# A change to a kernel

A Trainium2 kernel in raw Bass. Each change is traced through the code before it is run; then its result is given, and at the end why.

## The inputs

From the reference program:

~~~python
D_MODEL = 1024
BATCH = 1
SEQ = 1024
DEPTH = 1
DEC_BATCH = 1
DEC_SEQ = 64
PAST_LEN = 512
CHUNK = 64
HEAD_DIM = 64
A_HEADS = 8
A_KV = 2
IDX_HEADS = 4
IDX_DIM = 64
TOPK_MAX = 256
Q_BLOCK = 128
B_HEADS = 8
B_KV = 2
WINDOW = 128
W_CHUNKS = WINDOW // CHUNK
A_WIDTH = A_HEADS * HEAD_DIM
B_WIDTH = B_HEADS * HEAD_DIM
N_BUCKETS = 32
MAX_DISTANCE = 1024
EPS = 1e-6
NEG = -1e30
COL_NAMES = ('a_q', 'a_k', 'a_v', 'a_z', 'i_q', 'i_k', 'i_w', 'b_q', 'b_k', 'b_v', 'b_z', 'g_a', 'g_b')
COL_SIZES = (A_WIDTH, A_KV * HEAD_DIM, A_KV * HEAD_DIM, A_WIDTH, IDX_HEADS * IDX_DIM, IDX_DIM, IDX_HEADS,
             B_WIDTH, B_KV * HEAD_DIM, B_KV * HEAD_DIM, B_WIDTH, D_MODEL, D_MODEL)
IN_WIDTH = sum(COL_SIZES)
kernel_name = 'hybrid_dsa_swa_stream_step'
_drawn_inputs = setup_inputs
def setup_inputs(seed: int = 0) -> dict:
    key = jax.random.key(seed)
    ks = jax.random.split(key, 22)
    f32 = jnp.float32
    def nrm(k, shape, s=1.0):
        return s * jax.random.normal(k, shape, f32)
    wc = min(WINDOW, PAST_LEN)
    return {
        'x_prompt': nrm(ks[0], (BATCH, SEQ, D_MODEL)),
        'x_sample': nrm(ks[1], (DEC_BATCH, DEC_SEQ, D_MODEL)),
        'cache_a_k': nrm(ks[2], (DEPTH, DEC_BATCH, PAST_LEN, A_KV, HEAD_DIM)),
        'cache_a_v': nrm(ks[3], (DEPTH, DEC_BATCH, PAST_LEN, A_KV, HEAD_DIM)),
        'cache_a_ik': nrm(ks[4], (DEPTH, DEC_BATCH, PAST_LEN, IDX_DIM)),
        'cache_b_k': nrm(ks[5], (DEPTH, DEC_BATCH, wc, B_KV, HEAD_DIM)),
        'cache_b_v': nrm(ks[6], (DEPTH, DEC_BATCH, wc, B_KV, HEAD_DIM)),
        'c_prompt': nrm(ks[7], (BATCH, D_MODEL)),
        'c_sample': nrm(ks[8], (DEC_BATCH, D_MODEL)),
        'norm_g': 1.0 + nrm(ks[9], (DEPTH, D_MODEL), 0.05),
        'w_ada': nrm(ks[10], (DEPTH, D_MODEL, 3 * D_MODEL), 0.5 * D_MODEL ** -0.5),
        'b_ada': nrm(ks[11], (DEPTH, 3 * D_MODEL), 0.01),
        'w_in': nrm(ks[12], (DEPTH, D_MODEL, IN_WIDTH), D_MODEL ** -0.5),
        'a_q_norm': 1.0 + nrm(ks[13], (DEPTH, HEAD_DIM), 0.05),
        'a_k_norm': 1.0 + nrm(ks[14], (DEPTH, HEAD_DIM), 0.05),
        'b_q_norm': 1.0 + nrm(ks[15], (DEPTH, HEAD_DIM), 0.05),
        'b_k_norm': 1.0 + nrm(ks[16], (DEPTH, HEAD_DIM), 0.05),
        'b_sinks': nrm(ks[17], (DEPTH, B_HEADS)),
        'rel_bias': nrm(ks[18], (N_BUCKETS, A_HEADS + B_HEADS), 0.5),
        'w_oa': nrm(ks[19], (DEPTH, A_WIDTH, D_MODEL), A_WIDTH ** -0.5),
        'w_ob': nrm(ks[20], (DEPTH, B_WIDTH, D_MODEL), B_WIDTH ** -0.5),
        'w_out': nrm(ks[21], (DEPTH, D_MODEL, D_MODEL), D_MODEL ** -0.5),
    }
def setup_inputs(seed=0):
    import zlib
    import numpy as np
    out = dict(_drawn_inputs(seed))
    spreads = {}
    factors = {'cache_a_k': 5.068,
     'cache_a_v': 3.998,
     'cache_a_ik': 4.492,
     'b_ada': 4.099,
     'a_q_norm': 8.0,
     'b_q_norm': 43.38,
     'b_sinks': 64.0,
     'rel_bias': 6.302}
    for name, (base, spread) in spreads.items():
        noise = np.random.default_rng([zlib.crc32(name.encode()), seed]).standard_normal(out[name].shape)
        drawn = base * np.exp(spread * noise) if base else spread * noise
        out[name] = jnp.asarray(drawn.astype(out[name].dtype))
    for name, factor in factors.items():
        out[name] = (out[name] * factor).astype(out[name].dtype)
    return out
~~~

## The kernel

This version passes the check below. Parts that the changes do not touch are left out, as marked.

~~~python
import concourse.bass as bass
from concourse import mybir
from contextlib import ExitStack
F32 = mybir.dt.float32
F32R = mybir.dt.float32r
BF16 = mybir.dt.bfloat16
I32 = mybir.dt.int32
ALU = mybir.AluOpType
ACT = mybir.ActivationFunctionType
AX = mybir.AxisListType
D = 1024
KD = D // 128
SEQ, DEC, PAST, WIN = 1024, 64, 512, 128
TOK = SEQ + DEC
NT = SEQ // 128 + 1
SAMPLE = NT - 1
HD = 64
CHUNK = 64
IDX_W = 4 * HD + HD + 4
NAT_W = 1536
CW = 512
GROUPS = [(0, 384), (384, 384), (768, 320)]
NEG_BIG = 1e30
TAKEN = -3.0e38
KSEL, KSEL_S = 256, (PAST + DEC) // 4
BIAS_L = 1151
EPS = 1e-6
SBUF0 = 16512
def rows_of(t):
    return DEC if t == SAMPLE else 128
def keys_of(t):
    return PAST + DEC if t == SAMPLE else 128 * (t + 1)
def keys_b(t):
    return WIN + DEC if t == SAMPLE else (128 if t == 0 else 256)
def build_program(nc, t):
    ctx = ExitStack()
    with ctx:
        def at(name, shape, dt, offset):
            return nc.alloc_sbuf_tensor_at(name, shape, dt, offset=SBUF0 + offset)
        def sem(name):
            return ctx.enter_context(nc.semaphore(name))
        PS = ctx.enter_context(nc.psum_tensor("PS", [128, 8, 512], F32))
        def bank(b):
            return PS[:, b, :]
        HH = at("HH", [128, KD, TOK], F32R, 0)
        HL = at("HL", [128, KD, TOK], F32R, 34816)
        WB = 69632
        WH = [at(f"WH{i}", [128, KD, CW], F32R, WB + 32768 * i) for i in range(2)]
        WL = [at(f"WL{i}", [128, KD, CW], F32R, WB + 32768 * i + 16384) for i in range(2)]
        RAW = at("RAW", [128, 4, CW], F32, WB + 65536)
        XB = WB + 65536 + 8192
        XT = at("XT", [128, KD, TOK], F32, XB)
        IQT = at("IQT", [128, 4, TOK], F32R, XB)
        IKT = at("IKT", [128, 2, SEQ], F32R, XB + 17408)
        IKTS = at("IKTS", [128, 2, PAST + DEC], F32R, XB + 25600)
        STG2 = at("STG2", [128, 2, CW], F32, XB + 30208)
        STG = at("STG", [128, 3, CW], F32, XB)
        ZS = at("ZS", [128, 2, 384], F32, XB + 6144)
        ZC = at("ZC", [128, 2, 384], F32, XB + 9216)
        MASK = at("MASK", [128, 5184], BF16, XB + 24448)
        SCB = XB + 34816
        SC = at("SC", [128, 4800], F32, SCB)
        SM = SCB + 19200
        XNAT = [at(f"XN{i}", [128, D], F32, WB + 4096 * i) for i in range(8)] + \
               [at("XN8", [128, D], F32, WB + 32768)]
        WADA = [[at(f"WADA{f}_{k}", [128, D], F32, 34816 * (k // 4) + 17408 * f + 4096 * (k % 4)) for k in range(KD)]
                for f in range(2)]
        ONEH = at("ONEH", [32, BIAS_L], F32, WB + 32768 + 24576)
        BV = at("BV", [16, BIAS_L], F32, SCB + 12288)
        IRAW = at("IRAW", [128, KD, IDX_W], F32, SCB)
        SQJ = at("SQJ", [128, D], F32, WB + 32768 + 4096)
        SQA = at("SQA", [128, D], F32, WB + 32768 + 8192)
        MROW = at("MROW", [128, 2, 256], F32, WB + 32768 + 12288)
        WGATE = [at(f"WGATE{i}", [128, D], F32, XB + 12288 + 4096 * i) for i in range(2)]
        GSB = at("GSB", [128, D // 4], F32, XB + 20480)
        off = [SM]
        def small(name, shape, dt=F32):
            n = 1
            for s in shape[1:]:
                n *= s
            n *= 2 if dt == BF16 else 4
            h = at(name, shape, dt, off[0])
            off[0] += (n + 31) // 32 * 32
            return h
        IDF = small("IDF", [128, 128])
        IDR = small("IDR", [128, 128], F32R)
        IDB = small("IDB", [128, 128], BF16)
        GAM = small("GAM", [128, 4, HD])
        SINK = small("SINK", [128, 8])
        NSINK = small("NSINK", [128, 8])
        CS = small("CS", [128, KD, 2])
        CG = small("CG", [128, KD, 2])
        CSIL = small("CSIL", [128, KD, 32])
        ONE = small("ONE", [1, 32])
        NG = small("NG", [128, KD])
        BADA = small("BADA", [128, 24])
        RELB = small("RELB", [32, 16])
        MOD = small("MOD", [128, 16, 2])
        SCL = small("SCL", [128, KD, 2])
        SS = small("SS", [128, NT])
        RV = at("RV", [128, NT], F32, WB + 32768 + 14336)
        RI = at("RI", [128, NT], I32, WB + 32768 + 14336 + 64)
        RT = at("RT", [128, NT], F32, WB + 32768 + 14336 + 128)
        RY = small("RY", [128, NT])
        IW = small("IW", [128, NT, 4])
        M8 = small("M8", [128, 2, 8])
        NM = small("NM", [128, 2, 8])
        DEN = small("DEN", [128, 2, 8])
        ES = small("ES", [128, 2, 8])
        SD = small("SD", [128, 8])
        RDEN = small("RDEN", [128, 2, 8])
        IN2 = [at(f"IN{i}", [128, 6, 2, HD], F32R, off[0] + 3072 * i) for i in range(2)]
        NIDX = at("NIDX", [128, 2, IDX_W], F32, off[0] + 6144)
        CIK = at("CIK", [128, 4, HD], F32, off[0] + 6144 + 2624)
        SSQ = at("SSQ", [128, NT * 20], F32, off[0] + 9792)
        RVQ = at("RVQ", [128, NT * 20], F32, off[0])
        RIQ = at("RIQ", [128, NT * 20], I32, off[0] + 768)
        RTQ = at("RTQ", [128, NT * 20], F32, off[0] + 1536)
        RYQ = at("RYQ", [128, NT * 20], F32, XB + 23552)
        assert SBUF0 + off[0] + 9792 + 720 <= 229344, off[0]
        BTA = at("BTA", [128, 8, 1024], F32, 0)
        BTB = at("BTB", [128, 8, 256], F32, 32768)
        KTA = at("KTA", [128, 2, 2, SEQ], F32R, 40960)
        KTAS = at("KTAS", [128, 2, 2, PAST + DEC], F32R, 57344)
        QKV = at("QKV", [128, 2, NAT_W], F32, WB)
        QS = at("QS", [128, 16, 2, HD], F32R, WB + 12288)
        KS = at("KS", [128, 4, 4, HD], F32R, WB + 20480)
        QT = [at("QT0", [128, 16, 128], F32R, WB + 24576), at("QT1", [128, 16, 128], F32R, WB + 65536)]
        BT0 = at("BT0", [128, 8, 128], F32, WB + 65536)
        VA0 = at("VA0", [128, 128], F32, SCB + 18432)
        KTB = at("KTB", [128, 2, 2, SEQ], F32R, 102400)
        KTBS = at("KTBS", [128, 2, 2, WIN + DEC], F32R, 118784)
        VA = at("VA", [128, 8, 128], F32, 121856)
        VAS = at("VAS", [128, 5, 128], F32, 125952)
        VB = at("VB", [128, 8, 128], F32, 128512)
        VBS = at("VBS", [128, 2, 128], F32, 132608)
        XNB = at("XNB", [128, 20, HD], F32, XB + 8192)
        XG = at("XG", [128, 20, HD], F32, XB + 13312)
        LG = [at("LG0", [128, 1024], F32, XB), at("LG1", [128, 1024], F32, XB + 4096)]
        PB = [at("PB0", [128, 1024], F32, SCB), at("PB1", [128, 1024], F32, SCB + 4096), at("PB2", [128, 1024], F32, off[0] + 4096)]
        RB = at("RB", [128, 4, 128], F32, 67584)
        RDT = at("RDT", [8, 2, 128], F32, 133632)
        PT = [at("PT0", [128, 1024], F32, SCB + 8192), at("PT1", [128, 1024], F32, SCB + 12288),
              at("PT2", [128, 1024], F32, XB + 18432)]
        KSC = at("KSC", [128, 2, 4, HD], F32R, SCB + 16384)
        ATS = at("ATS", [128, 2, 4, 128], F32, off[0])
        CK = at("CK", [128, 5, 128], F32, off[0] + 8192)
        ZH = at("ZH", [128, KD, TOK], F32R, 0)
        ZL = at("ZL", [128, KD, TOK], F32R, 34816)
        MH = at("MH", [128, KD, TOK], F32R, 69632)
        ML = at("ML", [128, KD, TOK], F32R, 104448)
        ZST = [at(f"ZST{g}", [128, KD, GROUPS[g][1]], F32, (WB, WB + 12288, 122880)[g]) for g in range(3)]
        WOH = [at("WOH0", [128, KD, 128], F32R, 135168), at("WOH1", [128, KD, 128], F32R, XB)]
        WOL = [at("WOL0", [128, KD, 128], F32R, 139264), at("WOL1", [128, KD, 128], F32R, XB + 4096)]
        ORAW = at("ORAW", [128, 2, KD, 128], F32, XB + 8192)
        GT = at("GT", [128, 3, 2, 384], F32, XB + 16384)
        TM = at("TM", [128, 2, 3, 384], F32, XB + 25600)
        GATE = at("GATE", [128, 2, D], F32, SCB)
        YW = 256
        NYC = D // YW
        UH = [at("UH0", [128, KD, YW], F32R, SCB + 8192)] + \
             [at(f"UH{i}", [128, KD, YW], F32R, 16384 * (i - 1)) for i in range(1, NYC)]
        UL = [at("UL0", [128, KD, YW], F32R, off[0])] + \
             [at(f"UL{i}", [128, KD, YW], F32R, 16384 * (i - 1) + 8192) for i in range(1, NYC)]
        UQ = [at("UQ0", [128, 2, YW], F32, SCB + 16384), at("UQ1", [128, 2, YW], F32, off[0] + 8192)]
        URAW = [at(f"URAW{i}", [128, KD, YW], F32, XB + 8192 * i) for i in range(2)]
        XR = at("XR", [128, 3, YW], F32, 57344)
        YT = at("YT", [128, 3, YW], F32, 57344 + 3072)
        YO = at("YO", [128, 3, YW], F32, 57344 + 6144)
        snat = nc.dram_tensor("snat", [TOK, NAT_W], F32).ap()
        gz = nc.dram_tensor("gz", [3 * D, TOK], F32).ap()
        rdd = nc.dram_tensor("rdd", [2 * NT, 8, 128], F32).ap()
        attd = nc.dram_tensor("attd", [D, TOK], F32).ap()
        btad = nc.dram_tensor("btad", [128, 8, 1024], F32).ap()
        btbd = nc.dram_tensor("btbd", [128, 8, 256], F32).ap()
        bvd = nc.dram_tensor("bvd", [16, BIAS_L], F32).ap()
        gated = nc.dram_tensor("gated", [2, D], F32).ap()
# ... lines 178 to 233 left out
        kvc_in = sem("kvc_in")
        rest_in = sem("rest_in")
        bta_in = sem("bta_in")
        zt_in = sem("zt_in")
        qkv_in = [sem(f"qkv_in{i}") for i in range(2)]
        rms_ready = sem("rms_ready")
        xg_ready = sem("xg_ready")
# ... lines 241 to 248 left out
        min_done = sem("min_done")
        exp_done = sem("exp_done")
        tr_pe = sem("tr_pe")
        tev_dve = sem("tev_dve")
        tev_act = sem("tev_act")
        pv_pe = sem("pv_pe")
        sink_sum = sem("sink_sum")
        sink_act = sem("sink_act")
        rden_done = sem("rden_done")
        rdd_out = sem("rdd_out")
        rb_in = sem("rb_in")
        zr_done = sem("zr_done")
        att_done = sem("att_done")
# ... lines 262 to 283 left out
        SOFF = {}
        o = 0
        for tt in range(2, NT):
            SOFF[tt] = o
            o += keys_of(tt)
        MOFF = {}
        o = 0
        for tt in range(NT):
            MOFF[tt] = o
            o += keys_of(tt)
        PARTS = [(0, 128), (128, 512), (512, TOK)]
        SQ_ACT = (1, 3, 4, 5, 6, 7)
        HORDER = [(f, part) for f in range(2) for part in range(3)]
        W_HI = {4: 8, 5: 12}
        GK = KD + 1
        def tcols(tt):
            return slice(128 * tt, 128 * tt + rows_of(tt))
        CHUNKS = [("idx", 0, IDX_W)]
# ... lines 302 to 304 left out
        NCH = len(CHUNKS)
        PIECES = []
# ... lines 307 to 311 left out
        NP = len(PIECES)
        PEND = [len([1 for c, _, _ in PIECES if c <= e]) for e in range(NCH)]
        ZP = [p for p, (c, j, w) in enumerate(PIECES) if w[0] == "z"]
        GATE_AT = {ZP[j]: j for j in range(GK)}
        NAT0 = 4
        STG_Q = [p - NT for p in range(NP)]
        NST = [len([q for q in STG_Q if q >= 0 and q % 3 == i]) for i in range(3)]
        W_FIRST = 4
        def ibank(i):
            return (0, 1, 4, 5)[i] if i < NAT0 else 0
        def pbank(p):
            return (1, 1, 1, 1, 1, 0, 1, 0, 1)[p] if p < NT else (p - 7) % 4
        ITEMS = NT + PAST // 128
        EARLY_ROUNDS = 8
        SCORED = [tt for tt in range(2, NT)]
        SHEADS = [(tt, h) for tt in SCORED for h in range(4)]
        HEADS = [4 * (i % 2) + i // 2 for i in range(8)]
        UNITS = [(tt, br, h) for tt in range(NT) for br in range(2) for h in HEADS]
        NU = len(UNITS)
        OPROJ = [(0, 0), (0, 1), (1, 0), (1, 1), (0, 2), (1, 2)] + [(j, g) for j in range(2, KD) for g in range(3)]
        def unit_keys(u):
            tt, br, _ = UNITS[u]
            return keys_b(tt) if br else keys_of(tt)
        S0, S1 = -23, NU + 9
        TP = {s: [] for s in range(S0, S1)}
        for s in range(S0, S1):
            if 0 <= s - 2 < NU:
                for j in range((unit_keys(s - 2) + 511) // 512):
                    TP[s].append(("P", s - 2, j))
        for tt in range(NT):
            base = 16 * (tt - 1)
            for j in range(4):
                TP[base + 9 + j].append(("Q", tt, j))
            for j in range(2):
                TP[base + 13 + j].append(("K", tt, j))
        for i in range(5):
            TP[16 * (2 + i) + 6].append(("C", i, 0))
        for g in range(2 * NT):
            TP[8 * g + 10].append(("R", g, 0))
        TQ = [(s, x) for s in range(S0, S1) for x in TP[s]]
        TIDX = {x: q for q, (_, x) in enumerate(TQ)}
        EARLY_T = 4
        assert all(TQ[n][1] == ("Q", 0, n) for n in range(EARLY_T))
        PREP0 = {16 * (tt - 1): tt for tt in range(NT)}
        CACHE_STEP = {16 * (2 + i): i for i in range(5)}
        LOAD_AT, NORM_AT, SPLIT_AT = -7, -5, 2
        RB_AT = {8 * g + 11: g for g in range(2 * NT)}
        FIN_AT = {8 * g + 12: g for g in range(2 * NT)}
        ZR_AT, OUT_AT = ({8 * g + (d if g < 2 * NT - 1 else e): g for g in range(2 * NT)} for d, e in ((15, 13), (16, 14)))
        def prep(s, after):
            return PREP0.get(s - after)
        def k_stores(tt):
            return tt + 1 + (tt >= SAMPLE - 1) + (tt >= SAMPLE)
        EV = []
        for q, (_, x) in enumerate(TQ):
            if x[0] == "P" and unit_keys(x[1]) > 512:
                EV.append("SV"[x[2]])
            else:
                EV.append("V" if EV.count("V") <= EV.count("S") else "S")
        def evacs(q):
            return EV[:q + 1].count("V"), EV[:q + 1].count("S")
        def wait_evacs(eng, q):
            v, a = evacs(q)
            if v:
                eng.wait_ge(tev_dve, v)
            if a:
                eng.wait_ge(tev_act, a)
        def wait_evac(eng, q):
            eng.wait_ge(tev_dve if EV[q] == "V" else tev_act, evacs(q)[EV[q] == "S"])
        def last_t(u):
            return TIDX[("P", u, (unit_keys(u) + 511) // 512 - 1)]
        def t_evac(eng, copy, x, done):
            q = TIDX[x]
            eng.wait_ge(tr_pe, q + 1)
            src = bank(4 + q % 2).rearrange("p (b n) -> p b n", b=4)
            if x[0] == "P":
                u, j = x[1], x[2]
                r, nk = rows_of(UNITS[u][0]), unit_keys(u) - 512 * j
                full, part = min(4, nk // 128), nk % 128 if nk < 512 else 0
                dst = PT[u % 3][:, 512 * j:512 * (j + 1)].rearrange("p (b n) -> p b n", b=4)
                if u >= 3:
                    eng.wait_ge(pv_pe, (u - 3) // 2 + 1)
                if full:
                    last = copy(dst[:, 0:full, 0:r], src[:, 0:full, 0:r])
                if part:
                    last = copy(dst[0:part, full, 0:r], src[0:part, full, 0:r])
            elif x[0] == "Q":
                if x[1] == 1:
                    eng.wait_ge(min_done, 8)
                if x[1] >= 2:
                    eng.wait_ge(qk_pe, 16 * (x[1] - 1))
                r = rows_of(x[1])
                last = copy(QT[x[1] % 2][:, 4 * x[2]:4 * x[2] + 4, 0:r], src[:, :, 0:r])
            elif x[0] == "R":
                g, r = x[1], rows_of(x[1] // 2)
                if g >= 2:
                    eng.wait_ge(rdd_out, 16 * (g - 1))
                last = copy(RDT[:, g % 2, 0:r], src[0:8, 0, 0:r])
            else:
                if x[0] == "C":
                    dst = KTAS[:, :, :, 128 * x[1]:128 * (x[1] + 1)] if x[1] < 4 else KTBS[:, :, :, 0:WIN]
                elif x[1] == SAMPLE:
                    dst = KTBS[:, :, :, WIN:WIN + DEC] if x[2] else KTAS[:, :, :, PAST:PAST + DEC]
                else:
                    dst = (KTB if x[2] else KTA)[:, :, :, tcols(x[1])]
                r = rows_of(x[1]) if x[0] == "K" else 128
                last = copy(dst, bank(4 + q % 2).rearrange("p (a b n) -> p a b n", a=2, b=2)[:, :, :, 0:r])
            last.then_inc(done, 1)
        def rsqrt_chain(link, out, ss, v, i, tmp, scale):
            link(nc.vector.tensor_scalar(v, ss, scale, EPS, ALU.mult, ALU.add))
            link(nc.vector.tensor_scalar(i, v.bitcast(I32), 1, None, ALU.arith_shift_right))
            link(nc.vector.tensor_scalar(i, i, -1.0, float(0x5F3759DF), ALU.mult, ALU.add))
            for step in range(3):
                y = out if step else i.bitcast(F32)
                link(nc.vector.tensor_tensor(tmp, y, y, ALU.mult))
                link(nc.vector.tensor_tensor(tmp, tmp, v, ALU.mult))
                link(nc.vector.tensor_scalar(tmp, tmp, -0.5, 1.5, ALU.mult, ALU.add))
                link(nc.vector.tensor_tensor(out, y, tmp, ALU.mult))
        def token_scale(eng, k, a, b):
            for m0, m1, j in ((a, min(b, SEQ), 0), (SEQ, b, 1)):
                if m0 < m1:
                    x = XT[:, k, m0:m1]
                    if eng is nc.vector:
                        last = nc.vector.tensor_scalar(x, x, SCL[:, k, j:j + 1], MOD[:, k, j:j + 1], ALU.mult, ALU.add)
                    else:
                        last = nc.scalar.activation(x, x, ACT.Identity, scale=SCL[:, k, j:j + 1], bias=MOD[:, k, j:j + 1])
            return last
        w_all_v = t["w_all"].rearrange("(k p) n -> p k n", p=128)
        N_SMALL, N_LATE = 3, 4
        block = ctx.enter_context(nc.Block())
        @block.sync
        def _(sp):
            def raw_load(n):
                c, k = n // KD, n % KD
                if c >= NCH:
                    return
                if n >= KD + 4:
                    sp.wait_ge(lo_done, n - 3)
                _, c0, cw = CHUNKS[c]
                sp.dma_start(RAW[:, n % 4, 0:cw], w_all_v[:, k, c0:c0 + cw]).then_inc(raw_in[n % 4], 16)
            def iraw_load(f):
                sp.dma_start(IRAW[:, 4 * f:4 * f + 4, :], w_all_v[:, 4 * f:4 * f + 4, 0:IDX_W]).then_inc(iraw_in[f], 16)
            def wada_load(f, k):
                sp.dma_start(WADA[f][k][:].rearrange("p (t c) -> p t c", t=2),
                             t["w_ada"][128 * k:128 * (k + 1), 0:2 * D].rearrange("p (t c) -> p t c", t=2)[:, :, 512 * f:512 * (f + 1)]
                             ).then_inc(wada_in[f][k], 16)
            def wgate_load(k):
                if k >= GK:
                    return
                if k >= 2:
                    sp.wait_ge(wgate_pe, k - 1)
                if k < KD:
                    sp.dma_start(WGATE[k % 2][:], t["w_ada"][128 * k:128 * (k + 1), 2 * D:3 * D]).then_inc(wgate_in[k % 2], 16)
                else:
                    sp.dma_start(WGATE[k % 2][0:1, :], t["bada_gate"]).then_inc(wgate_in[k % 2], 16)
            def xn_load(tt):
                src = t["x_sample"] if tt == SAMPLE else t["x_prompt"][tcols(tt), :]
                sp.dma_start(XNAT[tt][0:rows_of(tt), :], src).then_inc(x_in[tt], 16)
# ... lines 470 to 494 left out
            for i in range(ITEMS):
# ... lines 496 to 501 left out
                if 0 <= j < NT:
                    sp.wait_ge(nat_copied, j + 1)
                    sp.dma_start(snat[tcols(j), 0:CW], STG2[0:rows_of(j), j % 2, :]).then_inc(stg2_out[j % 2], 16)
                if i < 4:
                    raw_load(2 * KD + i)
# ... lines 507 to 509 left out
            for p, (c, j, w) in enumerate(PIECES):
# ... lines 511 to 519 left out
                if w[0] == "nat":
                    r = rows_of(j)
                    sp.dma_start(snat[tcols(j), CW * (c - 1):CW * c], STG[0:r, q % 3, :]).then_inc(stg_out[q % 3], 16)
                else:
                    b = 4 * (c - 4) + w[1]
                    g0, gn = GROUPS[w[2]]
                    sp.dma_start(gz[128 * b:128 * (b + 1), g0:g0 + gn], STG[:, q % 3, 0:gn]).then_inc(stg_out[q % 3], 16)
                if j < KD:
                    raw_load(KD * (c + 1) + j + 4)
# ... lines 529 to 536 left out
                if c == NCH - 1 and j == 0:
# ... lines 538 to 542 left out
                    for tt in range(2):
                        sp.dma_start(QKV[:, tt, :], snat[tcols(tt), :]).then_inc(qkv_in[tt], 16)
                    for dst, src in ((t["pa_v"], snat[0:SEQ, 640:768]), (t["sa_v"], snat[SEQ:TOK, 640:768]),
                                     (t["pb_v"], snat[SEQ - WIN:SEQ, 1408:1536]),
# ... lines 547 to 556 left out
                if c == NCH - 1 and j == 8:
                    sp.wait_ge(xn4_ready, 1)
                    sp.dma_start(t["pa_k"][tcols(0), :], XNB[:, 8:10, :]).then_inc(k_out, 16)
            sp.wait_ge(piece_pe, NP)
            vp = snat[0:SEQ, :].rearrange("(n p) c -> p n c", p=128)
# ... lines 562 to 575 left out
            def o_load(j):
                if j >= KD:
                    return
                if j >= 2:
                    sp.wait_ge(ow_lo, j - 1)
                sp.dma_start(ORAW[:, j % 2, :, :], wo_v[:, :, 128 * j:128 * (j + 1)]).then_inc(oraw_in[j % 2], 16)
            def z_load(g):
                for i in range(2):
                    sp.wait_ge(att_out[i], 16 * min(3 * (g + 1), NT))
                g0, gn = GROUPS[g]
                sp.dma_start(ZST[g][:], att_v[:, :, g0:g0 + gn]).then_inc(z_in[g], 16)
            def g_load(i):
                j, g = OPROJ[i]
                g0, gn = GROUPS[g]
                for b in range(2):
                    sp.dma_start(GT[:, (i + 2) % 3, b, 0:gn], gz[D * (1 + b) + 128 * j:D * (1 + b) + 128 * (j + 1), g0:g0 + gn]).then_inc(g_in[i % 3], 16)
            def early_loads():
                sp.wait_ge(qs_lo, NT)
                sp.wait_ge(tr_pe, TIDX[("K", SAMPLE, 1)] + 1)
                sp.wait_ge(k_out, 16 * k_stores(SAMPLE))
                sp.wait_ge(xn4_ready, NT)
                z_load(0)
                z_load(1)
                for j in range(2):
                    o_load(j)
            for s in range(S0, S1):
                if s == NU - 14:
                    early_loads()
                if s == NU + 1:
                    sp.wait_ge(exp_done, NU)
                    g_load(0)
                if s == 13:
                    sp.dma_start(BTA[:, :, 0:768], btad[:, :, 0:768]).then_inc(bta_in, 16)
                tt = prep(s, LOAD_AT)
                if tt is not None and tt >= 2:
                    sp.wait_ge(xg_ready, tt - 1)
                    sp.dma_start(QKV[0:rows_of(tt), tt % 2, :], snat[tcols(tt), :]).then_inc(qkv_in[tt % 2], 16)
                if s % 8 == 1 and 9 <= s < NU + 8:
                    g = s // 8 - 1
                    r = rows_of(g // 2)
                    if g >= 2:
                        sp.wait_ge(att_out[g % 2], 16 * (g // 2))
                    sp.dma_start(ATS[:, g % 2, :, 0:r],
                                 gz[512 * (g % 2):512 * (g % 2) + 512, tcols(g // 2)].rearrange("(b p) n -> p b n", p=128)).then_inc(zt_in, 16)
                if s in RB_AT:
                    g = RB_AT[s]
                    r = rows_of(g // 2)
                    wait_evac(sp, TIDX[("R", g, 0)])
                    sp.dma_start(rdd[g, :, 0:r], RDT[:, g % 2, 0:r]).then_inc(rdd_out, 16)
                if s - 1 in RB_AT:
                    g = RB_AT[s - 1]
                    r = rows_of(g // 2)
                    sp.wait_ge(rdd_out, 16 * (g + 1))
                    if g >= 1:
                        sp.wait_ge(zr_done, g)
                    for kv in range(2):
                        sp.dma_start(RB[HD * kv:HD * (kv + 1), :, 0:r],
                                     bass.AP(rdd.tensor, 1024 * g + 512 * kv, [[0, HD], [128, 4], [1, r]])).then_inc(rb_in, 16)
                tt = prep(s, SPLIT_AT)
                if tt is not None:
                    r = rows_of(tt)
                    if tt >= 1:
                        sp.wait_ge(xn4_ready, tt + 1)
                        dst = t["sa_k"] if tt == SAMPLE else t["pa_k"][tcols(tt), :]
                        sp.dma_start(dst, XNB[0:r, 8:10, :]).then_inc(k_out, 16)
                    if tt == SAMPLE:
                        sp.dma_start(t["sb_k"][WIN - DEC:WIN, :], XNB[0:r, 18:20, :]).then_inc(k_out, 16)
                    if tt == SAMPLE - 1:
                        sp.dma_start(t["pb_k"], XNB[0:r, 18:20, :]).then_inc(k_out, 16)
                if s in OUT_AT:
                    g = OUT_AT[s]
                    tt, br = g // 2, g % 2
                    sp.wait_ge(zr_done, g + 1)
                    sp.dma_start(attd[512 * br:512 * (br + 1), tcols(tt)].rearrange("(b p) n -> p b n", p=128),
                                 ATS[:, g % 2, :, 0:rows_of(tt)]).then_inc(att_out[g % 2], 16)
            z_load(2)
# ... lines 652 to 669 left out
            def u_load(c):
                if c >= 3:
                    sp.wait_ge(u_lo, KD * (c - 1))
                sp.dma_start(URAW[c % 2][:], wout_v[:, :, YW * c:YW * (c + 1)]).then_inc(uraw_in[c % 2], 16)
            def x_load(i):
                if i >= NYC * NT:
                    return
                c, tt = i // NT, i % NT
                if i >= 3:
                    sp.wait_ge(y_add, i - 2)
                src = t["x_sample"] if tt == SAMPLE else t["x_prompt"][tcols(tt), :]
                sp.dma_start(XR[0:rows_of(tt), i % 3, :], src[:, YW * c:YW * (c + 1)]).then_inc(xr_in[i % 3], 16)
# ... lines 682 to 699 left out
        def u_low(pool, c):
            for k in range(KD):
                pool.wait_ge(u_hi, KD * c + k + 1)
                nc.gpsimd.tensor_tensor(UL[c][:, k, :], URAW[c % 2][:, k, :], UH[c][:, k, :].bitcast(F32), ALU.subtract).then_inc(u_lo, 1)
        @block.gpsimd
        def _(pool):
            def w_lo(n):
                c, k = n // KD, n % KD
                if c >= NCH:
                    return
                cw = CHUNKS[c][2]
                pool.wait_ge(hi_done, n + 1)
                raw = RAW[:, n % 4, 0:cw] if c else IRAW[:, k, :]
                nc.gpsimd.tensor_tensor(WL[c % 2][:, k, 0:cw], raw,
                                        WH[c % 2][:, k, 0:cw].bitcast(F32), ALU.subtract).then_inc(lo_done, 1)
# ... lines 715 to 750 left out
            def wo_low(j):
                pool.wait_ge(ow_hi, j + 1)
                nc.gpsimd.tensor_tensor(WOL[j % 2][:], ORAW[:, j % 2, :, :], WOH[j % 2][:].bitcast(F32), ALU.subtract).then_inc(ow_lo, 1)
# ... lines 754 to 835 left out
        def _(act):
# ... lines 837 to 864 left out
            def idx_out(i):
                r = rows_of(i)
                act.wait_ge(idx_pe, i + 1)
                if i >= 2:
                    act.wait_ge(ik_out[i % 2], 16 * (i // 2))
                    act.wait_ge(idx_lo, i - 1)
                nc.scalar.activation(NIDX[0:r, i % 2, :], bank(ibank(i))[0:r, 0:IDX_W], ACT.Copy).then_inc(idx_evac, 1)
# ... lines 872 to 893 left out
            def relus(tt):
                for h in range(4):
                    n = SHEADS.index((tt, h))
                    r, nk = rows_of(tt), keys_of(tt)
                    act.wait_ge(score_pe, n + 1)
                    v = PS[0:r, 4 + 2 * (n % 2):6 + 2 * (n % 2), :].rearrange("p b n -> p (b n)")[:, 0:nk]
                    nc.scalar.activation(v, v, ACT.Relu, scale=HD ** -0.5 * 0.5).then_inc(relu_done, 1)
# ... lines 901 to 946 left out
            def bias_table(j):
                if j < 4:
                    cols, dst, first = slice(256 * j, 256 * j + 256), btad, 127 + 256 * j
                else:
                    cols, dst, first = slice(0, 256), btbd, 8 * BIAS_L + 895
                act.wait_ge(bvd_out, 16)
                nc.scalar.dma_start(dst[:, :, cols].rearrange("p h j -> h p j"),
                                    bass.AP(bvd.tensor, first, [[BIAS_L, 8], [-1, 128], [1, 256]])).then_inc(bias_out, 16)
# ... lines 955 to 982 left out
            def attention_high(g, half):
                g0, gn = GROUPS[g]
                act.wait_ge(z_in[g], 16)
                ks = slice(4 * half, 4 * half + 4)
                nc.scalar.activation(ZH[:, ks, g0:g0 + gn], ZST[g][:, ks, :], ACT.Copy).then_inc(az_hi, 1)
            for s in range(S0, S1):
# ... lines 989 to 991 left out
                if s == 32:
                    act.wait_ge(rest_in, 96)
                for x in TP[s]:
                    if EV[TIDX[x]] == "S" and TIDX[x] != 1:
                        t_evac(act, nc.scalar.copy, x, tev_act)
                if 0 <= s < NU:
                    u = s
                    tt, br, h = UNITS[u]
                    r, nk = rows_of(tt), unit_keys(u)
                    act.wait_ge(min_done, u + 1)
                    if u >= 3:
                        act.wait_ge(tr_pe, last_t(u - 3) + 1)
                    nc.scalar.activation(PB[u % 3][0:r, 0:nk], LG[u % 2][0:r, 0:nk], ACT.Exp, scale=-1.0,
                                         bias=NM[0:r, br, h:h + 1], accum_out=DEN[0:r, br, h:h + 1]).then_inc(exp_done, 1)
                if s == NU - 3:
                    act.wait_ge(oraw_in[0], 16)
                    act.wait_ge(qk_pe, NU - 16)
                    nc.scalar.activation(WOH[0][:], ORAW[:, 0, :, :], ACT.Copy).then_inc(ow_hi, 1)
                if s in (NU - 1, NU + 1):
                    act.wait_ge(min_done, NU - 8)
                    attention_high(0, int(s == NU + 1))
                if s % 16 == 0 and 16 <= s <= NU:
                    g = s // 16 - 1
                    act.wait_ge(sink_sum, g + 1)
                    nc.scalar.activation(ES[0:rows_of(g), 0, :], SD[0:rows_of(g), :], ACT.Exp).then_inc(sink_act, 1)
                if s in CACHE_STEP:
# ... lines 1018 to 1022 left out
                    last.then_inc(cache_hi, 1)
            act.wait_ge(min_done, NU)
            act.wait_ge(pv_pe, NU // 2)
            for half in range(2):
                attention_high(1, half)
# ... lines 1028 to 1050 left out
        def _(dve):
            V = nc.vector
            steps = [0]
            def link(ins):
                steps[0] += 1
                ins.then_inc(dve_step, 1)
                dve.wait_ge(dve_step, steps[0])
# ... lines 1058 to 1101 left out
            def h_low(q, n):
                f, part = HORDER[q]
                a, b = PARTS[part]
                k = 4 * f + n
                dve.wait_ge(hh_done, 4 * q + n + 1)
                V.tensor_tensor(HL[:, k, a:b], XT[:, k, a:b], HH[:, k, a:b].bitcast(F32), ALU.subtract).then_inc(hl_done, 1)
            def idx_high(i):
                r = rows_of(i)
                slot = IN2[i % 2]
                if i >= 2:
                    dve.wait_ge(idx_t, i - 1)
                dve.wait_ge(idx_evac, i + 1)
                V.tensor_copy(slot[0:r, 0:4, 0, :], NIDX[0:r, i % 2, 0:256].rearrange("p (h d) -> p h d", h=4))
                V.tensor_copy(IW[0:r, i, :], NIDX[0:r, i % 2, 320:324])
                V.tensor_copy(slot[0:r, 4, :, :], NIDX[0:r, i % 2, 256:320].unsqueeze(1).broadcast_to([r, 2, HD])).then_inc(idx_hi, 1)
# ... lines 1117 to 1144 left out
            def pick_rounds(tiles, rounds, unroll, last=True):
                n = len(tiles)
                with dve.Fori(0, rounds // unroll):
                    for un in range(unroll):
                        for a, tt in enumerate(tiles):
                            r, w = rows_of(tt), SC[0:rows_of(tt), SOFF[tt]:SOFF[tt] + keys_of(tt)]
                            if un > 0:
                                dve.wait_ge(sel_step, 2 * n * un - n + a + 1)
                            V.max(M8[0:r, a, :], w).then_inc(sel_step, 1)
                        for a, tt in enumerate(tiles):
                            r, w = rows_of(tt), SC[0:rows_of(tt), SOFF[tt]:SOFF[tt] + keys_of(tt)]
# ... lines 1156 to 1162 left out
            def mask(tt):
                r, nk = rows_of(tt), keys_of(tt)
                V.tensor_scalar(MASK[0:r, MOFF[tt]:MOFF[tt] + nk], SC[0:r, SOFF[tt]:SOFF[tt] + nk],
                                -2.0e38, NEG_BIG, ALU.is_gt, ALU.mult).then_inc(mask_done, 1)
# ... lines 1167 to 1189 left out
            def attention_low(q):
                g, ks = q // 2, slice(4 * (q % 2), 4 * (q % 2) + 4)
                g0, gn = GROUPS[g]
                dve.wait_ge(az_hi, q + 1)
                V.tensor_tensor(ZL[:, ks, g0:g0 + gn], ZST[g][:, ks, :], ZH[:, ks, g0:g0 + gn].bitcast(F32), ALU.subtract).then_inc(az_lo, 1)
            for s in range(S0, S1):
                if s == NU + 2:
                    dve.wait_ge(qk_pe, NU)
                    attention_low(0)
                if s == NU + 4:
# ... lines 1200 to 1214 left out
                if 0 <= s < NU:
# ... lines 1216 to 1225 left out
                    if u >= 2:
                        dve.wait_ge(exp_done, u - 1)
                    v = PS[0:r, 2 * (u % 2):2 * (u % 2) + 2, :].rearrange("p b n -> p (b n)")[:, 0:nk]
                    V.tensor_tensor_reduce(out=LG[u % 2][0:r, 0:nk], in0=v, in1=bias, scale=1.0, scalar=init,
                                           op0=ALU.add, op1=ALU.min, accum_out=NM[0:r, br, h:h + 1]).then_inc(min_done, 1)
                if s % 16 == 0 and 16 <= s <= NU:
                    g = s // 16 - 1
                    r = rows_of(g)
# ... lines 1234 to 1236 left out
                    V.tensor_tensor(SD[0:r, :], NM[0:r, 1, :], SINK[0:r, :], ALU.add).then_inc(sink_sum, 1)
                for x in TP[s]:
                    if EV[TIDX[x]] == "V":
                        t_evac(dve, V.tensor_copy, x, tev_dve)
                if s % 8 == 1 and 9 <= s <= NU + 1:
                    g = s // 8 - 1
                    tt, br = g // 2, g % 2
                    r = rows_of(tt)
                    dve.wait_ge(exp_done, 8 * (g + 1))
                    if br:
                        dve.wait_ge(sink_act, tt + 1)
                        link(V.tensor_tensor(DEN[0:r, 1, :], DEN[0:r, 1, :], ES[0:r, 0, :], ALU.add))
                    if g >= 2:
                        dve.wait_ge(tr_pe, TIDX[("R", g - 2, 0)] + 1)
                    V.reciprocal(RDEN[0:r, br, :], DEN[0:r, br, :]).then_inc(rden_done, 1)
                if s in FIN_AT:
                    g = FIN_AT[s]
                    r = rows_of(g // 2)
                    dve.wait_ge(pv_pe, 4 * (g + 1))
                    dve.wait_ge(zt_in, 16 * (g + 1))
                    z = ATS[:, g % 2, :, 0:r]
                    V.tensor_tensor(z, bank(6 + g % 2).rearrange("p (b n) -> p b n", b=4)[:, :, 0:r], z, ALU.mult).then_inc(att_done, 1)
            attention_low(2)
# ... lines 1260 to 1284 left out
        def _(pe):
            T = nc.tensor
            def three(out, wh, wl, mh, ml, first, last):
                T.matmul(out, wh, mh, start=first, stop=False)
                T.matmul(out, wh, ml, start=False, stop=False)
                return T.matmul(out, wl, mh, start=False, stop=last)
            def ada(f, k):
                pe.wait_ge(wada_in[f][k], 16)
                for c in range(4):
                    last = T.matmul(PS[32 * c:32 * c + 32, 2 + f, 0:256], CSIL[:, k, :], WADA[f][k][:, 256 * c:256 * (c + 1)],
                                    start=(k == 0), stop=(k == KD - 1))
                if k == KD - 1:
                    last.then_inc(ada_done, 1)
            def mod_transposes(f):
                pe.wait_ge(mrow_ready, f + 1)
                for b in range(2):
                    last = T.transpose(bank(6 + f)[:, 128 * b:128 * (b + 1)], MROW[:, f, 128 * b:128 * (b + 1)], IDF[:])
                last.then_inc(mod_pe, 1)
            def project(i, f):
                r = rows_of(i)
                part = [q for q in range(3) if PARTS[q][1] >= 128 * i + r][0]
                pe.wait_ge(lo_done, 4 * (f + 1))
                pe.wait_ge(hl_done, 12 * f + 4 * part + 4)
                if i >= NAT0:
                    pe.wait_ge(idx_evac, 1 if i == NAT0 else i)
                for k in range(4 * f, 4 * f + 4):
                    last = three(bank(ibank(i))[0:r, 0:IDX_W], HH[:, k, tcols(i)], HL[:, k, tcols(i)],
                                 WH[0][:, k, 0:IDX_W], WL[0][:, k, 0:IDX_W], k == 0, k == KD - 1)
                if f == 1:
                    last.then_inc(idx_pe, 1)
            def ada_gate(k):
                pe.wait_ge(wgate_in[k % 2], 16 * (k // 2 + 1))
                if k == 0:
                    pe.wait_ge(acc_done, len(SHEADS))
                for c in range(4):
                    w = WGATE[k % 2][:, 256 * c:256 * (c + 1)] if k < KD else WGATE[k % 2][0:1, 256 * c:256 * (c + 1)]
                    last = T.matmul(PS[32 * c:32 * c + 32, 6, 0:256], CSIL[:, k, :] if k < KD else ONE[:], w,
                                    start=(k == 0), stop=(k == GK - 1))
                last.then_inc(wgate_pe, 1)
            def bias_rows(i):
                n = min(512, BIAS_L - 512 * i)
                T.matmul(bank((4, 5, 7)[i])[0:16, 0:n], RELB[:], ONEH[:, 512 * i:512 * i + n], start=True, stop=True).then_inc(bias_pe, 1)
            def x_transposes(tt):
                r = rows_of(tt)
                pe.wait_ge(xn_ready, tt + 1)
                for half in range(2):
                    q = 2 * tt + half
                    if q >= 2:
                        pe.wait_ge(xt_evac, q - 1)
                    for b in range(4):
                        k = 4 * half + b
                        last = T.transpose(bank(q % 2)[:, 128 * b:128 * b + r], XNAT[tt][0:r, 128 * k:128 * (k + 1)], IDF[0:r, 0:r])
                    last.then_inc(xt_pe, 1)
# ... lines 1338 to 1358 left out
            def score_head(tt, h):
                r, nk = rows_of(tt), keys_of(tt)
                keys = IKTS if tt == SAMPLE else IKT
                n = SHEADS.index((tt, h))
                if n >= 2:
                    pe.wait_ge(acc_done, n - 1)
                for b in range(0, nk, 512):
                    m = min(512, nk - b)
                    out = PS[0:r, 4 + 2 * (n % 2) + b // 512, 0:m]
                    for part in range(2):
                        last = T.matmul(out, IQT[:, h, tcols(tt)], keys[:, part, b:b + m], start=(part == 0), stop=(part == 1))
                last.then_inc(score_pe, 1)
            def piece(p, quarters=range(4)):
# ... lines 1372 to 1383 left out
                H, L = WH[c % 2], WL[c % 2]
# ... lines 1385 to 1395 left out
            def score(tt, p):
                for h in range(4):
                    if h == 0:
                        if p is not None:
                            piece(p, [0])
                        pe.wait_ge(idx_tev, ITEMS if tt == SAMPLE else tt + 1)
                    score_head(tt, h)
                    if p is not None and h >= 1:
                        piece(p, [h])
# ... lines 1405 to 1433 left out
            def transposes(x):
# ... lines 1435 to 1438 left out
                if x[0] == "P":
                    u = x[1]
                    tt = UNITS[u][0]
                    r, nk = rows_of(tt), unit_keys(u)
                    pe.wait_ge(exp_done, u + 1)
                    for b in range(4 * x[2], min(4 * x[2] + 4, (nk + 127) // 128)):
                        m = min(128, nk - 128 * b)
                        last = T.transpose(out[0:m, 128 * (b % 4):128 * (b % 4) + r], PB[u % 3][0:r, 128 * b:128 * b + m], IDF[0:r, 0:r])
                elif x[0] == "R":
                    g, r = x[1], rows_of(x[1] // 2)
                    pe.wait_ge(rden_done, g + 1)
                    last = T.transpose(out[0:8, 0:r], RDEN[0:r, g % 2, :], IDF[0:r, 0:r])
                else:
# ... lines 1452 to 1473 left out
            for s in range(S0, S1):
# ... lines 1475 to 1506 left out
                if 0 <= s - 3 < NU and s % 2 == 0:
# ... lines 1508 to 1515 left out
                    for b in range(kb):
                        m = min(128, nk - 128 * b)
                        for kv in range(2):
# ... lines 1519 to 1523 left out
                            last = T.matmul(PS[half, 6 + br, 128 * h:128 * h + r], v, PT[(u + kv) % 3][0:m, 128 * b:128 * b + r],
                                            start=(b == 0), stop=(b == kb - 1))
                    last.then_inc(pv_pe, 1)
            for i in range(3 * KD):
                j, g = OPROJ[i]
# ... lines 1529 to 1553 left out
_OUTS = [((1, SEQ, D)), ((1, DEC, D)),
         (1, 1, SEQ, 2, HD), (1, 1, SEQ, 2, HD), (1, 1, SEQ, HD), (1, 1, WIN, 2, HD), (1, 1, WIN, 2, HD),
         (1, 1, DEC, 2, HD), (1, 1, DEC, 2, HD), (1, 1, DEC, HD), (1, 1, WIN, 2, HD), (1, 1, WIN, 2, HD)]
_OUT_NAMES = ["y_prompt", "y_sample", "pa_k", "pa_v", "pa_ik", "pb_k", "pb_v", "sa_k", "sa_v", "sa_ik", "sb_k", "sb_v"]
_OUT_SHAPES = [(SEQ, D), (DEC, D), (SEQ, 128), (SEQ, 128), (SEQ, HD), (WIN, 128), (WIN, 128),
               (DEC, 128), (DEC, 128), (DEC, HD), (WIN, 128), (WIN, 128)]
def kernel(**inputs):
# ... lines 1561 to 1571 left out
    def cols(v):
        return np.ascontiguousarray(v.reshape(-1, 128).T)
# ... lines 1574 to 1594 left out
    for name, a in arrays.items():
        a = np.ascontiguousarray(a)
        ins[f"in_{name}"] = a
        t[name] = nc.dram_tensor(f"in_{name}", a.shape, mybir.dt.from_np(a.dtype), kind="ExternalInput").ap()
    for name, shape in zip(_OUT_NAMES, _OUT_SHAPES):
        t[name] = nc.dram_tensor(f"out_{name}", shape, F32, kind="ExternalOutput").ap()
# ... lines 1601 to 1604 left out
~~~

## The check

Each version is built for the chip and then run in the instruction-level simulator with its race detector on. The run must end, and the outputs must be finite and agree with the reference within bounds. A version can fail by a data race, a semaphore race, a deadlock, NaN or inf, wrong values, a read of memory that it has not written, or a refusal by the build. The simulator fills memory that was never written with NaN and refuses most reads of bytes that still belong to an earlier tile. The race detector takes semaphore waits and drains, with what follows from them, as order. Queue order serves between TensorE's matmuls and transposes, except in the row-tile case below; on another engine it does not order a compute instruction's write after an earlier compute instruction's read, whatever the distance. It also counts as data races, when nothing orders them, two engines on one PSUM bank and 32-partition quadrant, reads included; two matmuls from different row tiles of one tiling mode into one bank and quadrant; and two Pool instructions in which different Q7 cores both read or both write the same 16 partitions, the cores being counted from each operand's start partition. A wait on an engine's compute instruction covers its earlier compute instructions. Most reads of SBUF or PSUM bytes last written under another tensor's name are refused, padding included.

## Change 1, to the kernel above

~~~diff
--- before.py
+++ after.py
@@ -326,7 +326,9 @@
         SCORED = [tt for tt in range(2, NT)]
         SHEADS = [(tt, h) for tt in SCORED for h in range(4)]
         HEADS = [4 * (i % 2) + i // 2 for i in range(8)]
-        UNITS = [(tt, br, h) for tt in range(NT) for br in range(2) for h in HEADS]
+        UNITS = [(0, br, h) for br in range(2) for h in HEADS]
+        UNITS += [(tt, br, HEADS[2 * i + n]) for tt in range(1, NT) for i in range(4) for br in range(2) for n in range(2)]
+        GEND = [max(u for u, x in enumerate(UNITS) if x[:2] == (g // 2, g % 2)) + 1 for g in range(2 * NT)]
         NU = len(UNITS)
         OPROJ = [(0, 0), (0, 1), (1, 0), (1, 1), (0, 2), (1, 2)] + [(j, g) for j in range(2, KD) for g in range(3)]
         def unit_keys(u):
@@ -347,7 +349,7 @@
         for i in range(5):
             TP[16 * (2 + i) + 6].append(("C", i, 0))
         for g in range(2 * NT):
-            TP[8 * g + 10].append(("R", g, 0))
+            TP[GEND[g] + 2].append(("R", g, 0))
         TQ = [(s, x) for s in range(S0, S1) for x in TP[s]]
         TIDX = {x: q for q, (_, x) in enumerate(TQ)}
         EARLY_T = 4
@@ -355,9 +357,8 @@
         PREP0 = {16 * (tt - 1): tt for tt in range(NT)}
         CACHE_STEP = {16 * (2 + i): i for i in range(5)}
         LOAD_AT, NORM_AT, SPLIT_AT = -7, -5, 2
-        RB_AT = {8 * g + 11: g for g in range(2 * NT)}
-        FIN_AT = {8 * g + 12: g for g in range(2 * NT)}
-        ZR_AT, OUT_AT = ({8 * g + (d if g < 2 * NT - 1 else e): g for g in range(2 * NT)} for d, e in ((15, 13), (16, 14)))
+        RD_AT, RB_AT, FIN_AT = ({GEND[g] + d: g for g in range(2 * NT)} for d in (1, 3, 4))
+        ZR_AT, OUT_AT = ({GEND[g] + (d if g < 2 * NT - 1 else e): g for g in range(2 * NT)} for d, e in ((7, 5), (8, 6)))
         def prep(s, after):
             return PREP0.get(s - after)
         def k_stores(tt):
@@ -610,8 +611,8 @@
                 if tt is not None and tt >= 2:
                     sp.wait_ge(xg_ready, tt - 1)
                     sp.dma_start(QKV[0:rows_of(tt), tt % 2, :], snat[tcols(tt), :]).then_inc(qkv_in[tt % 2], 16)
-                if s % 8 == 1 and 9 <= s < NU + 8:
-                    g = s // 8 - 1
+                if s in RD_AT:
+                    g = RD_AT[s]
                     r = rows_of(g // 2)
                     if g >= 2:
                         sp.wait_ge(att_out[g % 2], 16 * (g // 2))
@@ -999,6 +1000,8 @@
                     tt, br, h = UNITS[u]
                     r, nk = rows_of(tt), unit_keys(u)
                     act.wait_ge(min_done, u + 1)
+                    if h == 0 and tt >= 1:
+                        act.wait_ge(rden_done, 2 * tt + br - 1)
                     if u >= 3:
                         act.wait_ge(tr_pe, last_t(u - 3) + 1)
                     nc.scalar.activation(PB[u % 3][0:r, 0:nk], LG[u % 2][0:r, 0:nk], ACT.Exp, scale=-1.0,
@@ -1238,11 +1241,11 @@
                 for x in TP[s]:
                     if EV[TIDX[x]] == "V":
                         t_evac(dve, V.tensor_copy, x, tev_dve)
-                if s % 8 == 1 and 9 <= s <= NU + 1:
-                    g = s // 8 - 1
+                if s in RD_AT:
+                    g = RD_AT[s]
                     tt, br = g // 2, g % 2
                     r = rows_of(tt)
-                    dve.wait_ge(exp_done, 8 * (g + 1))
+                    dve.wait_ge(exp_done, GEND[g])
                     if br:
                         dve.wait_ge(sink_act, tt + 1)
                         link(V.tensor_tensor(DEN[0:r, 1, :], DEN[0:r, 1, :], ES[0:r, 0, :], ALU.add))
@@ -1252,7 +1255,7 @@
                 if s in FIN_AT:
                     g = FIN_AT[s]
                     r = rows_of(g // 2)
-                    dve.wait_ge(pv_pe, 4 * (g + 1))
+                    dve.wait_ge(pv_pe, GEND[g] // 2)
                     dve.wait_ge(zt_in, 16 * (g + 1))
                     z = ATS[:, g % 2, :, 0:r]
                     V.tensor_tensor(z, bank(6 + g % 2).rearrange("p (b n) -> p b n", b=4)[:, :, 0:r], z, ALU.mult).then_inc(att_done, 1)
~~~

### Trace

1. The hunks, in order.
- `UNITS`: tile 0 keeps its order. Tiles 1 to 8 alternate two A units and two B units. New table `GEND`.
- `TP`: the "R" transpose moves to `GEND[g]+2`.
- `RD_AT`, `RB_AT`, `FIN_AT`, `ZR_AT`, `OUT_AT` are now keyed from `GEND`.
- SP: the ATS load uses `RD_AT` (semaphores `zt_in`, `att_out`).
- ACT: a new `rden_done` wait stands before exp at h == 0.
- DVE: the reciprocal uses `RD_AT` and `exp_done >= GEND[g]`; the final multiply uses `pv_pe >= GEND[g]//2`.
No buffer is added and no space changes.

2. Tables by hand. `HEADS` = 0,4,1,5,2,6,3,7. For tile tt >= 1, positions 0,1,4,5,8,9,12,13 are A and 2,3,6,7,10,11,14,15 are B. So GEND[0]=8, GEND[1]=16, GEND[2tt]=16tt+14 and GEND[2tt+1]=16tt+16. That gives 30,32 for tile 1, 78,80 for tile 4 and 142,144 for tile 8. NU stays 144. The h == 0 units are at 16tt and 16tt+2. All values are even, so `GEND[g]//2` counts whole pairs: 15 and 16 for tile 1, 71 and 72 for tile 8.

3. Can exp overwrite DEN before its reciprocal? Unit 16 (A, h 0) waits `rden_done >= 1`, so group 0 is done. Unit 18 (B, h 0) waits for 2, so group 1 is done. Unit 128 waits for 15, group 14. Group 2tt-1's reciprocal runs on DVE at s = 16tt+1 and needs `exp_done` 16tt and `sink_act` tt, both issued by ACT before unit 16tt+2. No cycle forms here, and the new wait closes the overwrite.

4. Does NM of the B branch survive until SD reads it? SD for tile tt-1 is computed at s = 16tt, and unit 16tt+2 now writes `NM[0:r, 1, 0]` two steps later instead of eight. DVE queue order alone is not enough. At s = 16tt+1, DVE executes `dve.wait_ge(sink_act, tt + 1)` with tt there naming the finished tile. ACT's increment follows `sink_sum`, which the SD instruction raised. That chain orders the read before the write.

5. PSUM banks 6 and 7 now fill alternately. Each head owns columns 128*h of `6 + br`, with `start=(b == 0)` per head, and a head's blocks run consecutively, so no accumulation is interrupted. PE's guard against overwriting a bank before its final multiply lies in lines 1508 to 1515, which are left out, so that part stays undecided.

6. Does the A work near the end collide with ZH? `attention_high(0, ...)` at s = 143 waits `min_done, NU - 8` = 136, and units 136,137,140,141 are now A units reading BTA at bytes 0 to 32768. The same ACT step first passes exp of unit 143, whose `act.wait_ge(min_done, u + 1)` asks for 144. All bias reads are over. WOH0 overlays QT1, last used by tile 7, and its wait for `qk_pe` 128 still covers this.

7. The ATS loads: how many are in flight on `zt_in`? Before, load g+1 stood at s = 8g+17, after SP's output of g at 8g+16. That output waited `zr_done, g + 1`, which lay beyond the final multiply of g. One load was outstanding at a time, so one counter served. Now tile 1 has RD_AT 31 (g=2) and 33 (g=3). Between them SP has no output (`OUT_AT` has 38 and 40). Before load 3 it waits only `att_out[1] >= 16`, the output of g=1. The wait in `s - 1 in RB_AT` for g=2 stands at s = 34, after load 3.

8. What does DVE wait on? At s = 34, `dve.wait_ge(zt_in, 16 * (g + 1))` with g=2 asks for 48. Loads 0 and 1 give 32. Loads 2 and 3 each add up to 16 and nothing orders load 3's increments after that wait. The Trainium skill's DMA page states that two DMAs in flight on one semaphore can let such a wait pass before the first has landed, and that completion is not FIFO per issuing engine. Load 3 writes ATS slot 1 while the multiply reads slot 0, so a passed wait does not prove slot 0 is filled. Could `pv_pe >= 15` close it? It says nothing about DMA. The ambiguity stands at tile 1 and repeats in every later tile (47/49 to 143/145).

9. The other keys: RB_AT gives 33,35 for tile 1 and FIN_AT 34,36, with no duplicates. RB for g=3 is loaded at s = 36 after `zr_done >= 3`, which needs only RB of g=2 and its multiply, both already issued.

10. `ZR_AT` and `OUT_AT` at the end: g=16 gives 142+7 = 149 and 142+8 = 150. The last group g=17 gives 144+5 = 149 and 144+6 = 150. The dicts keep g=17 only, so the output of g=16 is never issued. Formerly the keys were 143/149 and 144/150. Even-group outputs then number 8, and `att_out[0]` ends at 128. `z_load(2)` waits for 16*min(9, 9) = 144 on both, so SP stops for ever. If the unprinted Pool code uses `ZR_AT`, SP already sticks at s = 148 on `zr_done >= 17`.

11. Ranking. The lost output of group 16 is a hang on every schedule, but it is met only at the end of attention. The `zt_in` ambiguity is also structural: no printed wait separates load 3 from the wait for 48, and it is met in tile 1, long before. A race detector that works by ordering should report it when those instructions run. The forecast is a semaphore race first, with the hang behind it as the alternative if shared-counter loads on one queue are tolerated.

Verdict before the run: it fails with a semaphore race (chance of passing: 2 in 100).

### Result

The version failed with a semaphore race.

~~~text
SemaphoreRace: DVE (I-4651) waits for semaphore $191 zt_in >= 48, which can be met by SP (I-678) (incremented it to 48) and also by SP (I-680) (incremented it to 64): on hardware the wait may pass after either.
~~~

## Trying a fix

Step 8 found it: I-4651 is DVE's wait for 48 at g=2; I-678 is the ATS load of g=2, and I-680, reaching 64, that of g=3. One counter per ATS slot cures it. Step 10's key collision is mended too.

~~~diff
--- before.py
+++ after.py
@@ -235,5 +235,5 @@
         rest_in = sem("rest_in")
         bta_in = sem("bta_in")
-        zt_in = sem("zt_in")
+        zt_in = [sem(f"zt_in{i}") for i in range(2)]
         qkv_in = [sem(f"qkv_in{i}") for i in range(2)]
         rms_ready = sem("rms_ready")
@@ -359,5 +359,5 @@
         LOAD_AT, NORM_AT, SPLIT_AT = -7, -5, 2
         RD_AT, RB_AT, FIN_AT = ({GEND[g] + d: g for g in range(2 * NT)} for d in (1, 3, 4))
-        ZR_AT, OUT_AT = ({GEND[g] + (d if g < 2 * NT - 1 else e): g for g in range(2 * NT)} for d, e in ((7, 5), (8, 6)))
+        ZR_AT, OUT_AT = ({GEND[g] + (d if g < 2 * NT - 2 else e): g for g in range(2 * NT)} for d, e in ((7, 5), (8, 6)))
         def prep(s, after):
             return PREP0.get(s - after)
@@ -618,5 +618,5 @@
                         sp.wait_ge(att_out[g % 2], 16 * (g // 2))
                     sp.dma_start(ATS[:, g % 2, :, 0:r],
-                                 gz[512 * (g % 2):512 * (g % 2) + 512, tcols(g // 2)].rearrange("(b p) n -> p b n", p=128)).then_inc(zt_in, 16)
+                                 gz[512 * (g % 2):512 * (g % 2) + 512, tcols(g // 2)].rearrange("(b p) n -> p b n", p=128)).then_inc(zt_in[g % 2], 16)
                 if s in RB_AT:
                     g = RB_AT[s]
@@ -1257,5 +1257,5 @@
                     r = rows_of(g // 2)
                     dve.wait_ge(pv_pe, GEND[g] // 2)
-                    dve.wait_ge(zt_in, 16 * (g + 1))
+                    dve.wait_ge(zt_in[g % 2], 16 * (g // 2 + 1))
                     z = ATS[:, g % 2, :, 0:r]
                     V.tensor_tensor(z, bank(6 + g % 2).rearrange("p (b n) -> p b n", b=4)[:, :, 0:r], z, ALU.mult).then_inc(att_done, 1)
~~~

Each slot's next load waits for the output of group g-2, which follows that group's multiply, so every wait on its own counter has one way to be met. Groups 16 and 17 now get distinct steps, 147/148 and 149/150, and both slots end with nine outputs. The cost is one more semaphore. What remains open is unprinted: another use of `zt_in`, Pool's use of `ZR_AT`, and PE's guard on banks 6 and 7. Passing is more likely than not. Chance of passing: 77 in 100.

The patched version passed the check.

The run confirms that both repairs, the split counter and the new keys, together build, end and pass; it tested neither alone, and the patched version was not run on a chip. The patch cures the fault: it removes the shared count and adds no wait. It costs one semaphore. `ZR_AT` and `OUT_AT` of group 16 come two steps earlier than its other keys would give, at 147 and 148. The interleaving stays whole. The forecast named its unprinted points as open.

## Why change 1 failed

The deciding rule comes from the message and the DMA skill page: with two DMAs in flight on one semaphore, the later one's engine completions can satisfy the earlier one's wait. A chip could be harmed: the multiply could read stale `ATS` bytes. No chip run is shown.

In the kernel before the change, load 3 also stood at s = 33, but behind the output of group 2 at s = 32, which waited `zr_done` >= 3.

The trace in hindsight. The forecast before the run was right: a semaphore race came first. Steps 7 and 8 decided it, and they hold.

One reason in step 5 is false: a head's blocks do not run consecutively. The printed loop has `for kv in range(2)` inside `for b in range(kb)`, so the blocks of a pair's two heads alternate, each matmul writing `PS[half, 6 + br, ...]`; the lines that set `half` are not printed. Nor can each of the eight heads own 128 columns of its bank, as step 5 has it: the bank has 512, and the final multiply reads it as four blocks of 128, so two heads share each block of columns. The fault does not depend on this.

Step 10 holds when recounted: the keys of groups 16 and 17 collide at 149 and 150, a hang that the failing run never reached. The patched version does not have it: with `g < 2 * NT - 2` the keys are 147/148 for group 16 and 149/150 for group 17.

Steps 7 and 9 rested on unprinted Pool code for what `zr_done` implies. Step 5 left the PE guard on banks 6 and 7 open; the patched version's run reports no race there, which settles nothing about the chip.

To carry over. When a reordering shortens the distance between DMA loads that share one counting semaphore and are waited for one by one, check that the next load is still ordered either after the wait that counts the previous load or after that load has landed; otherwise restore that order or give the loads separate semaphores. When steps become keys of a dict with a special offset for the last entry, check that no two groups get the same key.
